# A change to a kernel

A Trainium2 kernel in raw Bass. Each change is traced through the code before it is run; then its result is given, and at the end why.

## The inputs

From the reference program:

~~~python
D_MODEL = 1024
BATCH = 1
SEQ = 512
DEPTH = 2
PLE_DIM = 256
MLA_HEADS = 8
MLA_NOPE = 64
MLA_ROPE = 32
MLA_V = 64
MLA_QK = MLA_NOPE + MLA_ROPE
MLA_Q_LORA = 384
MLA_KV_LORA = 128
ROPE_THETA = 10000.0
Q_BLOCK = 128
FNET_GROUPS = 4
GQA_Q_HEADS = 8
GQA_KV_HEADS = 2
GQA_GROUP = GQA_Q_HEADS // GQA_KV_HEADS
GQA_HEAD_DIM = 64
WINDOW = 128
WIN_BLOCK = 128
FFN_DIM = -(-8 * D_MODEL // (3 * 256)) * 256
RMS_EPS = 1e-6
IN_SPLITS = (MLA_Q_LORA, MLA_KV_LORA, MLA_ROPE,
             GQA_Q_HEADS * GQA_HEAD_DIM, GQA_KV_HEADS * GQA_HEAD_DIM, GQA_KV_HEADS * GQA_HEAD_DIM,
             D_MODEL, D_MODEL, D_MODEL)
IN_COLS = sum(IN_SPLITS)
HEAD_DIM = 64
A_HEADS = 8
B_HEADS = 4
DILATED_CONFIGS = ((128, 1), (512, 4), (2048, 16))
MAX_WINDOW = 2048
A_WIDTH = A_HEADS * HEAD_DIM
B_QK_WIDTH = B_HEADS * 2 * HEAD_DIM
B_V_WIDTH = B_HEADS * 2 * HEAD_DIM
ATTN_IN = 3 * A_WIDTH + 2 * B_QK_WIDTH + B_V_WIDTH
ATTN_OUT = A_WIDTH + B_V_WIDTH
LRU_WIDTH = D_MODEL
def setup_inputs(seed=0):
    out = dict(first_inputs(seed))
    for name, value in second_inputs(seed + 1).items():
        if name != "x":
            out[name + "_2"] = value
    return out
def setup_inputs(seed=0):
    import zlib
    import numpy as np
    out = dict(_drawn_inputs(seed))
    spreads = {}
    factors = {'mla_q_norm': 4.023,
     'gqa_sink': 5.316,
     'attn_norm_2': 6.695,
     'a_q_norm_2': 8.0,
     'a_k_norm_2': 8.0,
     'b_q_norm_2': 8.0,
     'b_k_norm_2': 8.0,
     'b_sub_norm_2': 8.0,
     'b_lam_q1_2': 7.848,
     'b_lam_k1_2': 8.0,
     'rec_norm_2': 8.0,
     'rec_conv_b_2': 5.307,
     'rec_gate_a_b_2': 58.297,
     'rec_gate_x_b_2': 56.971,
     'ffn_norm_2': 5.825,
     'ffn_conv_b_2': 8.0}
    for name, (base, spread) in spreads.items():
        noise = np.random.default_rng([zlib.crc32(name.encode()), seed]).standard_normal(out[name].shape)
        drawn = base * np.exp(spread * noise) if base else spread * noise
        out[name] = __import__('jax').numpy.asarray(drawn.astype(out[name].dtype))
    for name, factor in factors.items():
        out[name] = (out[name] * factor).astype(out[name].dtype)
    return out
~~~

## The kernel

This version passes the check below. Parts that the changes do not touch are left out, as marked.

~~~python
from contextlib import ExitStack
import numpy as np
import concourse.bass as bass
from concourse import mybir
P = 128
SEQ = 512
ST = SEQ // P
DM = 1024
DT = DM // P
LAYERS = 2
FFN1 = 2816
FT1 = FFN1 // P
# ... lines 13 to 55 left out
    at, n = {}, 0
# ... lines 57 to 67 left out
        at[name] = n
# ... lines 69 to 129 left out
class Stage:
    def __init__(self, kind, reps, units, tiles, per, *, u0, t0, base, rb=None, width=0, where=None, src=None, dst=None,
                 gain=None, n=0, stat=False, y=None, gy=None, t=0, made=None, kt=0, first=False, last=False, op=0, mode=None,
                 heads=0, comps=1, out=None, l=0, proj=None, rope=None, qk=None, att=None, norm=None, taps=0, ahead=None, put_off=False):
        self.kind, self.reps, self.units, self.tiles, self.per = kind, reps, units, tiles, per
        self.u0, self.t0, self.base = u0, t0, base
        self.rb, self.width, self.where = rb, width, where
        self.src, self.dst, self.gain, self.n, self.stat = src, dst, gain, n, stat
# ... lines 138 to 140 left out
        self.norm, self.taps, self.ahead, self.put_off = norm, taps, ahead, put_off
        self.tables, self.halves, self.begun, self.cq = None, False, False, None
    def at(self, signal, k, r=0):
        return self.base.get(signal, 0) + r * self.per.get(signal, 0) + k
    def unit(self, j, r=0):
        return self.u0 + r * self.units + j
    def bank(self, k):
        if self.kind in HOSTS:
            k %= BANKS - 1
        return (self.t0 + k) % BANKS
    def use(self, k, r=0):
        if self.kind in HOSTS:
            n = BANKS - 1
            return (self.t0 + k % n) // BANKS + k // n
        return (self.t0 + k) // BANKS + r * (self.tiles // BANKS)
    def heads_bank(self):
        return (self.t0 + BANKS - 1) % BANKS
    def heads_use(self, g):
        return (self.t0 + BANKS - 1) // BANKS + g
EARLY = set()
def plan():
    steps, count = [], {}
    at = [0, 0]
    def add(kind, reps=1, units=0, tiles=0, per=(), **opt):
        st = Stage(kind, reps, units, tiles, dict(per), u0=at[0], t0=at[1], base=dict(count), **opt)
        at[0] += reps * units
        at[1] += reps * tiles
        for k, v in st.per.items():
            count[k] = count.get(k, 0) + reps * v
        steps.append(st)
        return st
    def norm(rb, width, where="now", ahead=None):
        per = {k: 1 for k in ("norm_summed", "mean_square_ready", "factors_ready")}
        if where != "columns":
            per |= {"factors_spread": 1}
        if where == "inner":
            per |= {"factor_rows_ready": 1}
        return add("norm", per=per, rb=rb, width=width, where=where, ahead=None if ahead is None else early(ahead))
    def early(k):
        EARLY.add(at[0] + k)
        return at[0] + k
# ... lines 182 to 188 stand in the diff
                   ahead={k: early(v) if v >= AHEAD else v for k, v in (ahead or {}).items()})
    def need(kt):
        return count["operand_ready"] - kt
    def branch(kt, src, first, last, op=None, norms=(), reps=4, t=0):
        op, per = need(kt) if op is None else op, {"gate_ready": 2} | ({} if first else {"product_ready": 2})
        if last:
            per |= {"operand_hi_ready": 2, "operand_ready": 2}
        return add("branch", reps, 4, 4, per, kt=kt, src=src, first=first, last=last, op=op, norm=norms, t=t)
    def out_y(src, kt, y, op=None):
        n, op = -(-kt // BLOCKS), need(kt) if op is None else op
        add("zero", per={"sum_cleared": 1})
        return add("out_y", 2, 4 * n, 4, {"square_added": 4}, kt=kt, src=src, y=y, op=op, put_off=True)
    def residual(src, kt, gain):
        n, op = -(-kt // BLOCKS), need(kt)
        per = {}
        if gain:
            add("zero", per={"sum_cleared": 1})
            per = {"operand_hi_ready": 4, "operand_ready": 4, "square_ready": 4, "square_added": 4}
        return add("residual", 2, 4 * n, 4, per, kt=kt, src=src, gain=gain, op=op)
    def attention(mode, groups, out, **opt):
        pairs, host = groups * ST, opt.get("made")
        n = 2 * pairs
        per = {k: n for k in ("scores_ready", "exp_ready", "probs_ready", "probs_turned", "turned_copied")}
        per |= {k: pairs for k in ("neg_max_ready", "inverse_ready", "pair_multiplied")}
        per |= {"operand_hi_ready": 4, "operand_ready": 4}
        per |= {"gqa": {"scores_read": n, "bias_ready": n, "sinks_negated": 1}, "mla": {"max_ready": n},
                "banded": {"scores_read": n, "bias_scaled": DIL_H, "bias_ready": DIL_H + DIFF_H, "lambda_applied": DIFF_H * ST, "group_copied": DIFF_H}}[mode]
        if host is None:
            return add("attention", tiles=8, per=per, mode=mode, heads=groups, out=out, **opt)
        host.att = add("carried", per=per, mode=mode, heads=groups, out=out, **opt)
    tables = add("tables1", per={"table_stepped": 16, "table_looked_up": 9})
    start = add("init", tiles=DT, per={"rows_turned": DT, "dft_hi_ready": 1, "dft_lo_ready": 1})
    for l in range(LAYERS):
        if l == 0:
            operand("X", "H", "norm_mix_pre0", DT, True, made=start, ahead={3: 0, 5: 1, 6: 2, 7: 3})
        else:
            operand("X", "H", f"norm_mix_pre{l}", DT, True, y="YP", gy=f"norm_ple{l - 1}", ahead={1: 3})
        op = need(DT)
# ... lines 227 to 258 left out
        first.norm = norm("Y", DM, "woven")
        operand("X", "H", None, DT, False, y="YH", gy=f"norm_ffn_post{l}", ahead={1: 3})
        add("zero", per={"sum_cleared": 1})
        add("ple", units=9, tiles=12, per={"ple_projected": 3, "product_ready": DT, "square_ready": DT, "square_added": DT}, op=need(DT), made=first, put_off=True)
# ... lines 263 to 293 left out
def build(nc, wall, wnyq, xin, pin, posi, posc, cols, consts, gmask, dft, dftc, dil, lamv, out_):
    with ExitStack() as ctx:
        KB = 1024
        base = [RING]
        def place(name, shape, dt=F32, at=None):
            size = int(np.prod(shape[1:])) * 4
            if at is None:
# ... lines 301 to 306 left out
        X = place("X", [P, DT, SEQ])
        h_at = base[0]
        HH, HL = place("HH", [P, DT, SEQ], F32R), place("HL", [P, DT, SEQ], F32R)
        YH = place("YH", [P, DT, SEQ], at=h_at + 16 * KB)
# ... lines 311 to 320 left out
        SQ, TM = place("SQ", [P, 2, SEQ]), place("TM", [P, 2, SEQ])
        ACC = place("ACC", [P, SEQ])
# ... lines 323 to 335 left out
        LE = place("LE", [P, 2], at=o_at + 16 * KB + 128)
        SUBG = place("SUBG", [P, 1], at=o_at + 16 * KB + 192)
        GQ = place("GQ", [P, 2], at=o_at + 16 * KB + 160)
        SGX = place("SGX", [P, 2, SEQ], at=o_at + 14 * KB)
        LR = place("LR", [P, 4, DT], at=o_at + 16 * KB + 256)
        base[0] = nc.sbuf_usable_end
        def work(name, shape, at, dt=F32):
            return place(name, shape, dt, at=s_at + int(at * KB))
        XROWS = work("XROWS", [P, ST, DM], 0)
        POSI, POSC_I = work("POSI", [P, SEQ], 84, I32), work("POSC_I", [P, ST], 86, I32)
        POSF, POSC = work("POSF", [P, SEQ], 88), work("POSC", [P, ST], 90)
        ANG, TURN = work("ANG", [P, SEQ], 92), work("TURN", [P, SEQ], 94)
        GM, TDRAW = work("GM", [P, 3 * P], 96), work("TDRAW", [P, 2, FGROUP], 32)
        DFT, PG = work("DFT", [P, 2, ST, UH], 28), work("PG", [P, ST, FGROUPS, FGROUP], 37)
        OBH, OBL = work("OBH", [P, DT, UH], 53, F32R), work("OBL", [P, DT, UH], 61.5, F32R)
        WF, WN, NY = work("WF", [P, FOLDED, 2 * FGROUPS * P], 70), work("WN", [P, DM], 78), work("NY", [P, UH], 82)
        MG = work("MG", [P, DT, SEQ], 84)
        CQ, QC, K2 = work("CQ", [P, 4, SEQ], 0), work("QC", [P, 4, SEQ], 10), work("K2", [P, 2, SEQ], 18)
        VCT, VR, KRAW = work("VCT", [P, SEQ], 98), work("VR", [P, ST, P], 26), work("KRAW", [P, SEQ], 8)
        RBQ, RBK = work("RBQ", [P, SEQ], 76), work("RBK", [P, SEQ], 78)
        PT, PTG, BT = work("PT", [P, 4, SEQ], 28), work("PTG", [P, 4, SEQ], 40), work("BT", [P, 2, ST, 3 * P], 28)
        OCR, OCR2, OAR, GT = work("OCR", [P, 2, SEQ], 22), work("OCR2", [P, 1, SEQ], 48), work("OAR", [P, 4, SEQ], 36), work("GT", [P, SEQ], 100)
        CQH, CQL = work("CQH", [P, 4, SEQ], 28, F32R), work("CQL", [P, 4, SEQ], 36, F32R)
        QA, KA, VA = work("QA", [P, MLA_H, SEQ], 10), work("KA", [P, MLA_H, SEQ], 44), work("VA", [P, ST, SEQ], 0)
        OCH, OCL = work("OCH", [P, 4, SEQ], 60, F32R), work("OCL", [P, 4, SEQ], 68, F32R)
        OAH, OAL = work("OAH", [P, 4, SEQ], 60, F32R), work("OAL", [P, 4, SEQ], 68, F32R)
        MGH, MGL = work("MGH", [P, DT, SEQ], 28, F32R), work("MGL", [P, DT, SEQ], 44, F32R)
        F1H, F1L = work("F1H", [P, FT1, SEQ], 0, F32R), work("F1L", [P, FT1, SEQ], 44, F32R)
        POH, POL, PROWS = work("POH", [P, 2, SEQ], 92, F32R), work("POL", [P, 2, SEQ], 96, F32R), work("PROWS", [P, ST, PLE], 88)
        YP = work("YP", [P, DT, SEQ], 16)
        QKV, PT2 = work("QKV", [P, ST, 3 * DM], 0), work("PT2", [P, TURNED, SEQ], 48)
        BT2, SGY = work("BT2", [P, 4, SEQ], 72), work("SGY", [P, 2, SEQ], 96)
        VQ = work("VQ", [P, P], 48)
        O2H, O2L = work("O2H", [P, DT, SEQ], 64, F32R), work("O2L", [P, DT, SEQ], 80, F32R)
        F2H, F2L = work("F2H", [P, FT2, SEQ], 0, F32R), work("F2L", [P, FT2, SEQ], 48, F32R)
        GG, XR = work("GG", [P, DT, SEQ], 0), work("XR", [P, DT, SEQ], 16)
        XRH, XRL = work("XRH", [P, DT, SEQ], 32, F32R), work("XRL", [P, DT, SEQ], 48, F32R)
# ... lines 373 to 378 stand in the diff
        source = {"X": X, "CQ": CQ, "YH": YH, "YP": YP}
        RB = {"X": RBX, "Q": RBQ, "K": RBK}
        ps = [ctx.enter_context(nc.psum_tensor(f"ps{b}", [P, SEQ], F32)) for b in range(8)]
        turn_ps, stat_ps = ps[6:8], ps[7]
        conv_ps = ps[4:8]
        update_ps = ps[4:6]
        raw = [sem(f"raw{s}") for s in range(SLOTS)]
        wt_hi, wt_lo = sem("wt_hi"), sem("wt_lo")
        unit_used = sem("unit_used")
        bank_free = [sem(f"bank_free{b}") for b in range(BANKS)]
        x_in = [sem(f"x_in{h}") for h in range(2)]
        const_in = sem("const_in")
        ld, pos_in, turn_in = sem("ld"), sem("pos_in"), sem("turn_in")
        cst = sem("cst")
        S = {}
        def sig(name):
            if name not in S:
                S[name] = sem(name)
            return S[name]
        for st in STEPS:
            for name in st.per:
                sig(name)
        def repeat(e, st, body, peel=0):
            for r in range(min(peel, st.reps)):
                body(r)
            left = st.reps - peel
            if left == 1:
                body(st.reps - 1)
            elif left > 1:
                with e.Fori(peel, st.reps) as r:
                    body(r)
        def tile_of(t, A):
            return A[:, t, :] if isinstance(t, int) else A[:, bass.ds(t, 1), :].rearrange("p o s -> p (o s)")
        def col(name, t=0):
            c = COL[name] + t
            return COLS[:, c:c + 1] if isinstance(c, int) else COLS[:, bass.ds(c, 1)]
        def spans(mode, t):
# ... lines 416 to 422 left out
        def probs_at(st, q, c=None):
            A, s = (SG, 2 * (q % 3)) if q % 3 < 2 else (SGY if st.mode == "banded" else SGX, 0)
            return A[:, s:s + 2, :] if c is None else A[:, s + c, :]
# ... lines 426 to 450 left out
        def first_of(st):
            return st.made is not None and st.made.kind == "init"
        def on_pool(st, i):
            return st.y is not None and not st.gain and i % 2 == 1
# ... lines 455 to 478 left out
        def _(pe):
# ... lines 480 to 485 left out
            def tile(st, j, k, r, src, kt, k0=0, ready=None, start=True, stop=True):
# ... lines 487 to 491 left out
                for i in range(kt):
                    if ready is not None:
# ... lines 494 to 497 left out
            def norm(st):
                norm_sum(st)
                norm_spread(st)
            def norm_sum(st):
                if st.at("factor_rows_ready", 0) > 0:
                    pe.wait_ge(S["factor_rows_ready"], st.at("factor_rows_ready", 0))
                pe.wait_ge(S["square_added"], st.at("square_added", 0))
                for s in range(ST):
                    mm = pe.matmul(stat_ps[:, s:s + 1], ACC[:, s * P:(s + 1) * P], ONES[:, 0:1], start=True, stop=True)
                mm.then_inc(S["norm_summed"], 1)
# ... lines 508 to 602 left out
            def cq_sums(st, att):
# ... lines 604 to 606 left out
                for x, at in ((ACC[:, :], 0), (SQ[:, 0, :], ST)):
# ... lines 608 to 627 left out
            def proj(st):
                if st.made is None:
# ... lines 630 to 777 left out
                    if q < att.heads * ST:
                        scores(att, q)
                    if q > DEPTH:
                        value_products(att, q - DEPTH - 1)
                    if DEPTH <= q < att.heads * ST + DEPTH:
                        turn(att, q - DEPTH)
                    if r < DT - 2 and part_ < 2:
                        tile_part(st, 2 * r, 2 * r, pair["H"], DT, 4 * part_, 4 * part_ + 4)
                    elif r < DT - 2:
                        tile_part(st, 2 * r + 1, 2 * r + 1, pair[st.src], st.kt, 0, st.kt)
            def out_y(st):
                n = st.units // 4
                def body(r):
                    for j in range(st.units):
                        if st.halves and r == 0:
                            half_tile(st, j, 1)
                            continue
                        k0 = (j % n) * BLOCKS
                        tile(st, j, j // n, r, pair[st.src], min(BLOCKS, st.kt - k0), k0,
                             st.op if isinstance(r, int) and r == 0 and j < n else None, j % n == 0, j % n == n - 1)
                repeat(pe, st, body, 1)
            def part(st, j, k, src, i, start, stop):
                s = st.unit(j) % SLOTS
                return three(ps[st.bank(k)][:, :], (slice(None), s, slice(i * P, i * P + P)), src[0][:, i, :], src[1][:, i, :],
                             start, stop)
            def opened(st, j):
                weights(st.unit(j))
                pe.wait_ge(bank_free[st.bank(j)], st.use(j))
            def opening_slow(st):
                for j in range(3):
                    opened(st, j)
                for i in range(DT + LAG):
                    if i < DT:
                        pe.wait_ge(S["operand_ready"], st.op + i + 1)
                        for j in range(2):
                            mm = part(st, j, j, pair["H"], i, i == 0, i == DT - 1)
                            if i == DT - 1:
                                mm.then_inc(unit_used, 1)
# ... lines 816 to 826 stand in the diff
            def opening_first(st):
                for j in range(4):
                    tile(st, j, j, 0, pair["H"], DT, ready=st.op if j == 0 else None)
                    if j == 1:
                        norm_sum(st.norm)
                    if j == 2:
                        norm_spread(st.norm)
            def opening_fast(st):
                for j in range(2):
                    opened(st, j)
                for i in range(DT):
                    pe.wait_ge(S["operand_ready"], st.op + i + 1)
                    if i == DT // 2:
                        norm_sum(st.norm)
                    if i == DT - 1:
                        norm_spread(st.norm)
                    for j in range(2):
                        mm = part(st, j, j, pair["H"], i, i == 0, i == DT - 1)
                        if i == DT - 1:
                            mm.then_inc(unit_used, 1)
                for j in range(2, 4):
                    tile(st, j, j, 0, pair["H"], DT)
            def loop_h(st):
                def body(r):
                    if isinstance(r, int) and r == 0:
                        (opening_fast if st.norm.ahead is None else opening_slow)(st)
                        return
                    for j in range(4):
                        tile(st, j, j, r, pair["H"], DT)
                repeat(pe, st, body, 1)
            def qkv(st):
                def body(r):
                    first = isinstance(r, int) and r == 0 and st.norm is not None
                    for m in range(st.units // 2):
                        if st.qk is not None and m == 3:
                            for i in range(4):
                                turn_qk(st.qk, i)
                        weights(st.unit(2 * m + 1, r))
# ... lines 865 to 883 left out
            def opening_rows(st, s0):
# ... lines 885 to 898 left out
                norm_sum(st.norm)
# ... lines 900 to 956 left out
            def ple_first(st):
# ... lines 958 to 961 left out
                norm_sum(st.norm)
# ... lines 963 to 1005 left out
        def _(act):
# ... lines 1007 to 1021 left out
                            else 16 * (n // SLOTS + 1))
                act.activation(WHI[:, s, :], WRAW[:, s, :], ACT.Copy).then_inc(wt_hi, 1)
            def square(st, src, i, r=0, done="square_ready", slot=None):
                if st.at("square_added", i - 1) > 0:
                    act.wait_ge(S["square_added"], st.at("square_added", i - 1, r))
                act.activation(SQ[:, i % 2 if slot is None else slot, :], src, ACT.Square)\
                   .then_inc(S[done] if isinstance(done, str) else done, 1)
            def init(st):
                act.dma_start(CONST[:, :], consts).then_inc(const_in, 16)
                act.dma_start(COLS[:, :], cols).then_inc(ld, 16)
                act.wait_ge(ld, 16)
            def turns(st):
                act.wait_ge(turn_in, 16 * TURN_LOADS)
                act.activation(TDH[:, :, :], TDRAW[:, :, :], ACT.Copy).then_inc(S["dft_hi_ready"], 1)
            def angles(st):
                act.wait_ge(S["table_stepped"], st.at("table_stepped", 3))
                for t in range(ST):
                    a, b = spans("gqa", t)
                    act.activation(GD[:, t, 0:(b - a) * P], POSF[:, a * P:b * P], ACT.Abs, bias=POSC[:, t:t + 1])\
                       .then_inc(S["table_looked_up"], 1)
                act.wait_ge(S["table_stepped"], st.at("table_stepped", 11))
                act.activation(SIN[:, :], ANG[:, :], ACT.Sin).then_inc(S["table_looked_up"], 1)
                act.activation(TURN[:, :], ANG[:, :], ACT.Abs).then_inc(S["table_looked_up"], 1)
            def cosines(st):
                act.wait_ge(S["table_stepped"], st.at("table_stepped", 12))
                act.activation(COS[0:MLA_QK, :], TURN[0:MLA_QK, :], ACT.Sin).then_inc(S["table_looked_up"], 1)
                act.activation(COS[MLA_QK:P, :], ANG[MLA_QK:P, :], ACT.Sin).then_inc(S["table_looked_up"], 1)
            def operand(st):
                src, (hi, lo) = source[st.src], pair[st.dst]
                if st.made is not None and st.made.kind == "proj":
                    for k in range(4):
                        act.wait_ge(bank_free[st.made.bank(k)], st.made.use(k) + 1)
                for i in range(st.n):
                    t = st.t + i
                    if st.y:
                        act.wait_ge(S["residual_updated"], st.at("residual_updated", i + 1))
                    if first_of(st):
                        act.wait_ge(bank_free[st.made.bank(i)], st.made.use(i) + 1)
# ... lines 1060 to 1066 stand in the diff
                    for i in range(st.n):
                        square(st, src[:, i, :], i)
            def norm(st):
                if st.ahead is not None:
                    split_early(st.ahead)
                if st.where == "columns":
                    act.wait_ge(S["factors_ready"], st.at("factors_ready", 1))
                if st.where != "inner":
                    return
                act.wait_ge(S["factors_spread"], st.at("factors_spread", 1))
                act.activation(RB[st.rb][:, :], stat_ps[:, :], ACT.Copy).then_inc(S["factor_rows_ready"], 1)
            def fourier(st):
                for part in range(2):
                    act.dma_start(DFT[:, part, :, :], dft[part].rearrange("(s p) n -> p s n", p=P)).then_inc(S["dft_loaded"], 16)
                act.wait_ge(S["nyquist_cleared"], st.at("nyquist_cleared", 2))
                act.dma_start(WN[0:FGROUPS, :], wnyq[st.l]).then_inc(S["nyquist_loaded"], 16)
                for k in range(2 * ST):
                    pair_, s = k // ST, k % ST
                    act.wait_ge(S["channels_transformed"], st.at("channels_transformed", k + 1))
                    act.activation(PG[:, s, 2 * pair_:2 * pair_ + 2, :], ps[st.bank(k)][:, :].rearrange("p (g n) -> p g n", g=2),
                                   ACT.Copy, scale=RC["X"][:, s:s + 1]).then_inc(bank_free[st.bank(k)], 1)
                for i in range(2 * FGROUPS):
                    k = COLS_EVEN + i
                    act.wait_ge(S["tokens_transformed"], st.at("tokens_transformed", i + 1))
                    act.activation(OBH[:, i, :], ps[st.bank(k)][:, 0:UH], ACT.Copy).then_inc(S["operand_hi_ready"], 1)
                k = NYQUIST
                act.wait_ge(S["tokens_transformed"], st.at("tokens_transformed", 9))
                act.activation(NY[0:FGROUPS, :], ps[st.bank(k)][0:FGROUPS, 0:UH], ACT.Copy).then_inc(bank_free[st.bank(k)], 1)
            def fourier_branch(st):
                att = st.att
                for q in range(att.heads * ST + DEPTH + 1):
                    n, odd = divmod(q, 2)
                    if q < att.heads * ST:
                        exponentials(att, q)
                    if DEPTH <= q < att.heads * ST + DEPTH:
                        turned_copies(att, q - DEPTH)
                    if q < 2 * DT:
                        split_of(st, q)
# ... lines 1105 to 1120 left out
            def cq_square(st, i):
# ... lines 1122 to 1125 left out
                dst = ACC[:, :] if i == 0 else SQ[:, (i - 1) % 2, :]
                act.activation(dst, CQ[:, i, :], ACT.Square).then_inc(S["cq_square_ready"], 1)
# ... lines 1128 to 1166 left out
            def proj(st):
                for j in range(11):
                    act.wait_ge(unit_used, st.unit(j))
                    split_of(st, j)
                    if st.tables is not None:
# ... lines 1172 to 1232 left out
            def out_y(st):
                n = st.units // 4
                def body(r):
                    for j in range(st.units):
                        k = j // n
                        act.wait_ge(unit_used, st.unit(j if j % n == n - 1 else j - 1, r) + 1)
                        if j % n == n - 1:
                            act.wait_ge(S["square_added"], st.at("square_added", k - 1, r))
                            act.activation(tile_of(r * 4 + k, source[st.y]), ps[st.bank(k)][:, :], ACT.Copy)
                            act.activation(SQ[:, k % 2, :], ps[st.bank(k)][:, :], ACT.Square).then_inc(bank_free[st.bank(k)], 1)
                        split_of(st, j, r)
                repeat(act, st, body)
            def residual(st):
                n = st.units // 4
                def body(r):
                    for j in range(st.units):
                        k = j // n
                        if j % n == n - 1 and st.gain:
                            act.wait_ge(bank_free[st.bank(k)], st.use(k, r) + 1)
                            act.wait_ge(S["square_added"], st.at("square_added", k - 1, r))
                            t = r * 4 + k
                            act.activation(tile_of(t, HH), tile_of(t, X), ACT.Copy, scale=col(st.gain, t)).then_inc(S["operand_hi_ready"], 1)
                            act.activation(SQ[:, k % 2, :], tile_of(t, X), ACT.Square).then_inc(S["square_ready"], 1)
# ... lines 1256 to 1267 left out
                            act.activation(tile_of(r * 2 + j // 2, F1H), TM[:, j // 2, :], ACT.Copy).then_inc(S["operand_hi_ready"], 1)
# ... lines 1269 to 1286 left out
            def ple(st):
# ... lines 1288 to 1295 left out
                def product_square(n):
                    act.wait_ge(S["product_ready"], st.at("product_ready", n + 1))
                    square(st, YP[:, n, :], n)
# ... lines 1299 to 1310 left out
            def qkv(st):
                def body(r):
                    for m in range(st.units // 2):
# ... lines 1314 to 1327 left out
                        if st.n:
# ... lines 1329 to 1331 left out
                            for n in range(8 * m, 8 * m + 8) if m < 2 else ():
# ... lines 1333 to 1335 left out
                                act.activation(SQ[:, n % 2, :], QKV[:, n % 4, c0:c0 + SEQ], ACT.Square).then_inc(S["qk_square_ready"], 1)
# ... lines 1337 to 1347 left out
            def sub_norm(st):
                for h in range(DIFF_H):
                    act.wait_ge(S["group_copied"], st.att.at("group_copied", h + 1))
                    act.activation(PT2[:, h, :], UB[:, h, :], ACT.Square).then_inc(S["out_square_ready"], 1)
# ... lines 1352 to 1368 left out
                            act.activation(tile_of(r * 2 + j // 2, F2H), SG[:, j, :], ACT.Copy).then_inc(S["operand_hi_ready"], 1)
# ... lines 1370 to 1377 left out
                        act.activation(tile_of(t, XRH), tile_of(t, XR), ACT.Copy).then_inc(S["operand_hi_ready"], 1)
                        split_of(st, j, r)
                repeat(act, st, body)
            def rec_lru(st):
# ... lines 1382 to 1395 left out
                for n in range(DT):
# ... lines 1397 to 1403 left out
                    act.activation(SQ[:, n % 2, :], DECAY[:, n, :], ACT.Square).then_inc(S["decay_squared"], 1)
# ... lines 1405 to 1439 left out
        def _(dve):
# ... lines 1441 to 1464 left out
                c1 = 6.28125
                c2 = float(np.float32(int((2 * np.pi - c1) * 2 ** 20)) / np.float32(2 ** 20))
                c3 = float(np.float32(2 * np.pi - c1 - c2))
                step(dve.tensor_scalar(ANG[:, :], POSF[:, :], INVF[:, 0:1], None, ALU.mult))
                step(dve.tensor_scalar(TURN[:, :], ANG[:, :], float(np.float32(1 / (2 * np.pi))), None, ALU.mult))
                step(dve.tensor_scalar(TURN[:, :], TURN[:, :], magic, None, ALU.add))
                step(dve.tensor_scalar(TURN[:, :], TURN[:, :], magic, None, ALU.subtract))
                for c in (c1, c2, c3):
                    step(dve.scalar_tensor_tensor(ANG[:, :], TURN[:, :], -c, ANG[:, :], ALU.mult, ALU.add))
                step(dve.tensor_scalar(ANG[:, :], ANG[:, :], 3.1415925, -3.1415925, ALU.min, ALU.max))
            def cosines(st):
                dve.wait_ge(S["table_looked_up"], st.at("table_looked_up", ST + 2))
                dve.tensor_scalar(TURN[:, :], TURN[:, :], -1.0, float(np.float32(np.pi / 2)), ALU.mult, ALU.add).then_inc(S["table_stepped"], 1)
                for t in range(ST):
                    a, b = spans("gqa", t)
                    at = (a - t + 1) * P
                    dve.tensor_tensor(GD[:, t, 0:(b - a) * P], GD[:, t, 0:(b - a) * P], GM[:, at:at + (b - a) * P], ALU.add)\
                       .then_inc(S["table_stepped"], 1)
            def operand(st):
                src, (hi, lo) = source[st.src], pair[st.dst]
                if st.y:
                    dve.wait_ge(S["factors_spread"], st.at("factors_spread", 0))
                    dve.wait_ge(S["operand_ready"], st.at("operand_ready", 0))
                for i in range(st.n + 1):
                    if st.y and i < st.n:
                        dve.scalar_tensor_tensor(update_ps[i % 2][:, :], source[st.y][:, i, :], col(st.gy, i), stat_ps[:, :], ALU.mult,
                                                 ALU.mult).then_inc(S["update_ready"], 1)
                        dve.wait_ge(S["update_ready"], st.at("update_ready", i + 1))
                        dve.tensor_tensor(X[:, i, :], X[:, i, :], update_ps[i % 2][:, :], ALU.add).then_inc(S["residual_updated"], 1)
                    if i and not on_pool(st, i - 1):
                        t = st.t + i - 1
                        if i > 1 and on_pool(st, i - 2):
                            dve.wait_ge(S["operand_ready"], st.at("operand_ready", i - 1))
                        dve.wait_ge(S["operand_hi_ready"], st.at("operand_hi_ready", i))
                        h = hi[:, t, :].bitcast(F32)
                        if st.gain:
                            dve.scalar_tensor_tensor(lo[:, t, :], src[:, t, :], col(st.gain, i - 1), h, ALU.mult, ALU.subtract)\
# ... lines 1502 to 1507 stand in the diff
                        dve.wait_ge(S["square_ready"], st.at("square_ready", i + 1))
                        add_square(st, i, 0, i % 2)
            def norm(st):
                dve.wait_ge(S["norm_summed"], st.at("norm_summed", 1))
                if st.at("factor_rows_ready", 0) > 0:
                    dve.wait_ge(S["factor_rows_ready"], st.at("factor_rows_ready", 0))
                dve.tensor_scalar(VAR[:, 0:ST], stat_ps[:, 0:ST], 1.0 / st.width, EPS, ALU.mult, ALU.add).then_inc(S["mean_square_ready"], 1)
            def zero(st):
                dve.memset(ACC[:, :], 0.0).then_inc(S["sum_cleared"], 1)
            def add_square(st, k, r, slot):
                dve.wait_ge(S["square_added"], st.at("square_added", k, r))
                dve.wait_ge(S["sum_cleared"], st.at("sum_cleared", 1 if first_of(st) else 0))
                dve.tensor_tensor(ACC[:, :], ACC[:, :], SQ[:, slot, :], ALU.add).then_inc(S["square_added"], 1)
            def remainder(st, dst, src, k, r, gain=None):
                hi, lo = dst
                dve.wait_ge(S["operand_hi_ready"], st.at("operand_hi_ready", k, r))
                if gain is None:
                    dve.tensor_tensor(lo, src, hi.bitcast(F32), ALU.subtract).then_inc(S["operand_ready"], 1)
                else:
                    dve.scalar_tensor_tensor(lo, src, gain, hi.bitcast(F32), ALU.mult, ALU.subtract).then_inc(S["operand_ready"], 1)
            def fold_of(st, j, r=0):
                n = st.unit(j, r) + AHEAD
                if n in FOLDS:
                    fold(n)
            def fold(n):
                f, s, half_ = FOLDS[n], n % SLOTS, FGROUPS * P
                dve.wait_ge(raw[s], 16 * (n // SLOTS + 1))
                if f >= FOLDED:
                    dve.wait_ge(wt_lo, FOLD_UNITS[f - FOLDED] + 1)
                for part, op in enumerate((ALU.add, ALU.subtract)):
                    dve.tensor_tensor(WF[:, f % FOLDED, part * half_:(part + 1) * half_], WRAW[:, s, 0:half_], WRAW[:, s, half_:2 * half_],
                                      op).then_inc(S["weights_folded"], 1)
            def fourier(st):
                for i in range(2 * FGROUPS):
                    k = COLS_EVEN + i
                    dve.wait_ge(S["operand_hi_ready"], st.at("operand_hi_ready", i + 1))
                    dve.tensor_tensor(OBL[:, i, :], ps[st.bank(k)][:, 0:UH], OBH[:, i, :].bitcast(F32), ALU.subtract)\
# ... lines 1545 to 1618 left out
            def scaled(st, k, r, dst, src=None, rb=None, const=None):
                src = ps[st.bank(k)][:, :] if src is None else src
                rb = RBX[:, :] if rb is None else rb
                if const is None:
# ... lines 1623 to 1642 left out
            def proj(st):
# ... lines 1644 to 1647 left out
                for k in range(len(dst)):
                    fold_of(st, k)
                    if st.tables is not None:
# ... lines 1651 to 1766 left out
            def residual(st):
                n = st.units // 4
                def body(r):
                    for k in range(4):
# ... lines 1771 to 1773 left out
                        if st.gain:
                            remainder(st, (tile_of(t, HH), tile_of(t, HL)), tile_of(t, X), k + 1, r, col(st.gain, t))
                            dve.wait_ge(S["square_ready"], st.at("square_ready", k + 1, r))
# ... lines 1777 to 1796 left out
                    dve.tensor_tensor(POL[:, t, :], ps[st.bank(t)][:, :], POH[:, t, :].bitcast(F32), ALU.subtract).then_inc(S["operand_ready"], 1)
                    dve.wait_ge(S["operand_ready"], st.at("operand_ready", t + 1))
                    dve.engine_nop().then_inc(bank_free[st.bank(t)], 1)
            def ple(st):
                def add_to_sum(n):
                    dve.wait_ge(S["square_ready"], st.at("square_ready", n + 1))
# ... lines 1803 to 1825 left out
            def qkv(st):
                if not st.n:
                    return
                for n in range(16):
                    dve.wait_ge(S["qk_square_ready"], st.at("qk_square_ready", n + 1))
                    dve.tensor_reduce(VQ[:, n * 8:(n + 1) * 8], SQ[:, n % 2, :].rearrange("p (a c) -> p a c", c=HD), AXX, ALU.add)\
# ... lines 1832 to 1898 left out
            def rec_lru(st):
# ... lines 1900 to 1924 left out
                for k in range(DT):
                    dve.wait_ge(S["tanh_ready"], st.at("tanh_ready", k + 1))
                    dve.wait_ge(S["decay_squared"], st.at("decay_squared", k + 1))
                    dve.scalar_tensor_tensor(RT[:, k, :], SQ[:, k % 2, :], 1.0, RT[:, k, :], ALU.add, ALU.mult).then_inc(S["decay_rest_ready"], 1)
# ... lines 1929 to 1940 left out
                    if k:
                        remainder(st, (ROH[:, k - 1, :], ROL[:, k - 1, :]), GG[:, k - 1, :], k, 0)
                remainder(st, (ROH[:, DT - 1, :], ROL[:, DT - 1, :]), GG[:, DT - 1, :], DT, 0)
            does = dict(init=init, operand=operand, norm=norm, zero=zero, fourier=fourier, fourier_branch=fourier_branch, branch=branch, branch_mla=branch_mla, proj=proj,
                        mla_heads=mla_heads, rope=rope, attention=attention, out_y=out_y, residual=residual, swiglu=swiglu,
                        ple_in=ple_in, ple=ple, tables2=tables2, qkv=qkv, qk_norm=qk_norm, sub_norm=sub_norm, zero_u=zero_u,
                        conv_ffn=conv_ffn, rec_conv=rec_conv, rec_lru=rec_lru)
            for st in STEPS:
                if st.kind in does:
                    does[st.kind](st)
        @block.gpsimd
        def _(pool):
            def remainder_of(st, j, r=0):
                n = st.unit(j) + AHEAD
                if isinstance(r, int) and (n + r * st.units >= NU or n + r * st.units in EARLY):
                    return
                s = n % SLOTS
                pool.wait_ge(wt_hi, n + 1 + r * st.units)
                if isinstance(r, int) and n + r * st.units in FOLDS:
                    whole = WF[:, FOLDS[n + r * st.units] % FOLDED, :]
                else:
                    whole = WRAW[:, s, :]
                pool.tensor_tensor(WLO[:, s, :], whole, WHI[:, s, :].bitcast(F32), ALU.subtract).then_inc(wt_lo, 1)
            def init(st):
                pool.wait_ge(cst, 3)
            def fourier(st):
                pool.memset(WN[:, :], 0.0).then_inc(S["nyquist_cleared"], 1)
                pool.memset(NY[:, :], 0.0).then_inc(S["nyquist_cleared"], 1)
            def remainder_early(n):
                pool.wait_ge(wt_hi, n + 1)
                pool.tensor_tensor(WLO[:, n % SLOTS, :], WRAW[:, n % SLOTS, :], WHI[:, n % SLOTS, :].bitcast(F32), ALU.subtract)\
                    .then_inc(wt_lo, 1)
            def units(st):
                def body(r):
                    for j in range(st.units):
                        if not (st.put_off and r == st.reps - 1 and j == st.units - 1):
                            remainder_of(st, j, r)
                last = st.u0 + st.reps * st.units + AHEAD >= NU
# ... lines 1979 to 1987 stand in the diff
                        pool.wait_ge(S["operand_hi_ready"], st.at("operand_hi_ready", i + 1))
                        if i and not on_pool(st, i - 1):
# ... lines 1990 to 2000 stand in the diff
                pool.wait_ge(S["mean_square_ready"], st.at("mean_square_ready", 1))
                pool.tensor_tensor(RC[st.rb][:, 0:ST], VAR[:, 0:ST], NEGH[:, 0:ST], ALU.pow).then_inc(S["factors_ready"], 1)
                if st.where in ("now", "woven"):
                    for late in STEPS[max([0] + [k for k in range(STEPS.index(st)) if STEPS[k].where in ("now", "woven")]):STEPS.index(st)]:
                        if late.put_off:
                            remainder_of(late, late.units - 1, late.reps - 1)
                if st.ahead is not None:
                    remainder_early(st.ahead)
            def bias_tile(st, h, t):
                slope = -float(np.float32(2.0 ** (-8.0 * (h + 1) / GQA_H)))
                w = (spans("gqa", t)[1] - spans("gqa", t)[0]) * P
                pool.tensor_scalar(BT[:, h % 2, t, 0:w], GD[:, t, 0:w], slope, 1.0, ALU.mult, ALU.mult).then_inc(S["bias_ready"], 1)
            def bias_of(st, n):
                slope = -float(np.float32(2.0 ** (-8.0 * (n + 1) / (DIL_H + DIFF_H))))
                g = n // 2 if n < DIL_H else n - DIL_H // 2
                if g >= 2:
                    pool.wait_ge(S["scores_read"], st.at("scores_read", 8 * (g - 1)))
                if n >= DIL_H:
                    pool.tensor_scalar(BT2[:, 2 * (g % 2), :], DIL[:, 2, :], slope, 1.0, ALU.mult, ALU.mult).then_inc(S["bias_ready"], 1)
                    return
                slot = BT2[:, 2 * (g % 2) + n % 2, :]
                pool.tensor_scalar(slot, DIL[:, 0, :], slope, 1.0, ALU.mult, ALU.mult).then_inc(S["bias_scaled"], 1)
                pool.wait_ge(S["bias_scaled"], st.at("bias_scaled", n + 1))
                pool.tensor_tensor(slot, slot, DIL[:, 1, :], ALU.add).then_inc(S["bias_ready"], 1)
            def probs_scaled(st, q):
                g, t = pairs_of(st)[q]
                a, b = spans(st.mode, t)
                if differential(st, g):
                    pool.wait_ge(S["lambda_applied"], st.at("lambda_applied", q - DIL_H // 2 * ST + 1))
                else:
                    pool.wait_ge(S["inverse_ready"], st.at("inverse_ready", q + 1))
                for c in range(2):
                    p, s = probs_at(st, q, c)[:, 0:(b - a) * P], 2 * (q % 3) + c
                    pool.tensor_scalar(p, p, RS[:, s:s + 1], 1.0, ALU.mult, ALU.mult).then_inc(S["probs_ready"], 1)
            def bias_pair(st, q):
                g, t = pairs_of(st)[q]
                if q >= ST:
# ... lines 2038 to 2040 left out
            def fourier_branch(st):
# ... lines 2042 to 2046 left out
                for q in range(att.heads * ST + 1):
# ... lines 2048 to 2051 left out
                    if q in (3, 4):
# ... lines 2053 to 2055 left out
                        pool.tensor_tensor(ACC[:, :], ACC[:, :], SQ[:, q - 3, :], ALU.add).then_inc(S["cq_square_added"], 1)
# ... lines 2057 to 2108 left out
def packed_columns(inputs):
    cols = np.zeros((P, N_COLS), np.float32)
    for name, c in COL.items():
# ... lines 2112 to 2115 left out
        if tap is not None:
# ... lines 2117 to 2167 left out
~~~

## The check

Each version is built for the chip and then run in the instruction-level simulator with its race detector on. The run must end, and the outputs must be finite and agree with the reference within bounds. A version can fail by a data race, a semaphore race, a deadlock, NaN or inf, wrong values, a read of memory that it has not written, or a refusal by the build. The simulator fills memory that was never written with NaN and refuses most reads of bytes that still belong to an earlier tile.

## Change 1, to the kernel above

~~~diff
--- before.py
+++ after.py
@@ -182,7 +182,7 @@
     def operand(src, dst, gain, n, stat, y=None, gy=None, t=0, made=None, ahead=None):
         per = {"operand_hi_ready": n, "operand_ready": n}
         if stat:
-            per |= {"square_ready": n, "sum_cleared": 1, "square_added": n}
+            per |= {"square_ready": n} | ({"square_added": n - 1} if y else {"sum_cleared": 1, "square_added": n})
         if y:
             per |= {"update_ready": n, "residual_updated": n}
         return add("operand", per=per, src=src, dst=dst, gain=gain, n=n, stat=stat, y=y, gy=gy, t=t, made=made,
@@ -373,6 +373,7 @@
         RT, IT = work("RT", [P, DT, SEQ], 64), work("IT", [P, DT, SEQ], 80)
         DECAY = work("DECAY", [P, DT, SEQ], 32)
         ROH, ROL = work("ROH", [P, DT, SEQ], 16, F32R), work("ROL", [P, DT, SEQ], 48, F32R)
+        SQS = work("SQS", [P, DT, SEQ], 52)
         YROWS = work("YROWS", [P, ST, DM], 0)
         pair = {"H": (HH, HL), "OB": (OBH, OBL), "OC": (OCH, OCL), "OA": (OAH, OAL), "MG": (MGH, MGL), "CQ": (CQH, CQL),
                 "F1": (F1H, F1L), "O2": (O2H, O2L), "F2": (F2H, F2L), "RO": (ROH, ROL)}
@@ -816,11 +817,11 @@
                     if i >= LAG:
                         mm = part(st, 2, 2, pair["H"], i - LAG, i == LAG, i == DT + LAG - 1)
                 mm.then_inc(unit_used, 1)
-                if st.norm is not None:
-                    norm_sum(st.norm)
                 opened(st, 3)
                 for i in range(DT):
-                    if i == DT // 2 and st.norm is not None:
+                    if i == 1 and st.norm is not None:
+                        norm_sum(st.norm)
+                    if i == 5 and st.norm is not None:
                         norm_spread(st.norm)
                     mm = part(st, 3, 3, pair["H"], i, i == 0, i == DT - 1)
                 mm.then_inc(unit_used, 1)
@@ -1060,7 +1061,7 @@
                     scale = dict(scale=col(st.gain, i)) if st.gain else {}
                     act.activation(hi[:, t, :], src[:, t, :], ACT.Copy, **scale).then_inc(S["operand_hi_ready"], 1)
                     if st.stat and not first_of(st):
-                        square(st, src[:, t, :], i)
+                        act.activation(SQS[:, i, :], src[:, t, :], ACT.Square).then_inc(S["square_ready"], 1)
                     if i in st.ahead:
                         split_early(st.ahead[i])
                 if first_of(st):
@@ -1502,6 +1503,12 @@
                                .then_inc(S["operand_ready"], 1)
                         else:
                             dve.tensor_tensor(lo[:, t, :], src[:, t, :], h, ALU.subtract).then_inc(S["operand_ready"], 1)
+                if st.stat and not first_of(st):
+                    for i in range(1, st.n):
+                        dve.wait_ge(S["square_ready"], st.at("square_ready", i + 1))
+                        if i > 1:
+                            dve.wait_ge(S["square_added"], st.at("square_added", i - 1))
+                        dve.tensor_tensor(ACC[:, :], SQS[:, 0, :] if i == 1 else ACC[:, :], SQS[:, i, :], ALU.add).then_inc(S["square_added"], 1)
                 if first_of(st):
                     dve.memset(ACC[:, :], 0.0).then_inc(S["sum_cleared"], 1)
                     for i in range(st.n):
@@ -1979,9 +1986,6 @@
                 repeat(pool, st, body, st.reps if last or st.put_off else 1)
             def operand(st):
                 src, (hi, lo) = source[st.src], pair[st.dst]
-                if st.stat and not first_of(st):
-                    pool.memset(ACC[:, :], 0.0).then_inc(S["sum_cleared"], 1)
-                    pool.wait_ge(S["sum_cleared"], st.at("sum_cleared", 1))
                 for i in range(st.n):
                     if on_pool(st, i):
                         t = st.t + i
@@ -1990,11 +1994,6 @@
                             pool.wait_ge(S["operand_ready"], st.at("operand_ready", i))
                         h = hi[:, t, :].bitcast(F32)
                         pool.tensor_tensor(lo[:, t, :], src[:, t, :], h, ALU.subtract).then_inc(S["operand_ready"], 1)
-                    if st.stat and not first_of(st):
-                        pool.wait_ge(S["square_ready"], st.at("square_ready", i + 1))
-                        if i:
-                            pool.wait_ge(S["square_added"], st.at("square_added", i))
-                        pool.tensor_tensor(ACC[:, :], ACC[:, :], SQ[:, i % 2, :], ALU.add).then_inc(S["square_added"], 1)
                     if i in st.ahead:
                         remainder_early(st.ahead[i])
             def norm(st):
~~~

### Trace

1. Hunks in order.
- `operand` planning: with `stat` and `y`, `square_added` is declared `n - 1` times and `sum_cleared` not at all.
- New `SQS`, `[P, DT, SEQ]` F32 at work offset 52 KB: 8 × 512 × 4 = 16 KB, so 52 to 68.
- `opening_slow`: `norm_sum` moves behind `opened(st, 3)` and behind part 0 of unit 3; `norm_spread` moves from i = 4 to i = 5.
- ACT `operand`: the square goes to `SQS[:, i, :]` with no `square_added` wait.
- DVE `operand`: seven adds into `ACC` after the remainder loop.
- Pool `operand`: memset, its wait, and the eight adds are removed.

2. Do the counts match? Layer 0's first operand has `made=start` and no `y`: it declares 8 and 1, and keeps the DVE memset and eight `add_square`. Layer 1's has `y="YP"`, n = 8: it declares 7. DVE i = 1..7 gives 7 increments. ACT still gives eight `square_ready`. The `norm` stage's base therefore includes 7, and `pe.wait_ge(S["square_added"], st.at("square_added", 0))` is met exactly by the last add. A stat operand with neither `y` nor `made=init` would declare 8 and give 7. None is printed; some calls lie in left-out lines.

3. DVE adds by hand, base B for squares and A for adds. i = 1 waits `square_ready` B+2, so both SQS 0 and SQS 1 are written; it writes ACC = SQS0 + SQS1 and does not read old ACC. i = 2 waits B+3 and A+1, which is the first add's completion. i = 4 waits B+5 and A+3. i = 7 waits B+8 and A+6. Every same-engine read-after-write on ACC has its semaphore wait, which the Trainium skill's VectorE page says the DRAIN does not replace. Both inputs are SBUF tensors beginning at partition 0, so the two-quadrant hazard does not arise.

4. Does the first add overwrite ACC while PE still reads it for the earlier norm? With `y`, DVE first does `dve.wait_ge(S["factors_spread"], st.at("factors_spread", 0))`. The spread follows `norm_sum` on PE, and matmuls complete in program order by the TensorE page. Earlier ACC writers were observed by that same PE wait. Closed. A later `zero` memset of ACC is on DVE behind `norm`'s `norm_summed` wait, hence after the new reads.

5. Does dropping `sum_cleared` hurt others? `add_square` waits `st.at("sum_cleared", 0)` for later stages, and that base now omits the operand's increment. Each later `zero` adds its own 1 and declares 1. The levels agree.

6. SQ reuse. ACT's next square in `out_y` waits base + k - 1. For k = 0 this is base - 1, formerly proving that the slot-0 reader had finished. Now the adds of an operand with `y` do not read SQ at all, and earlier SQ readers that raise `square_added` precede the previous norm. With k = 1 the wait is base + 0. No slot is overwritten early.

7. SQS against earlier tenants of 52 to 68: MGL (44–60), OBH and OBL (53–70), F1L (44–88), OCH/OAH (60–76), KA. ACT writes SQS i only after `residual_updated` i+1, whose DVE producer follows `factors_spread`. PE reached that spread after the products that read MGL or F1L. KA and similar intermediates are consumed before those operands become ready. PG reaches 53 (37 + 16) and also precedes. YP is 16–32, HH/HL and X lie outside the work area. No tenant that must survive the operand appears: PROWS is at 88 and POH/POL at 92–100.

8. SQS against later tenants. Could ACT write PG or QKV/PT2, or Pool something else, while DVE still reads SQS? PG uses `RC["X"]`, produced by Pool after `mean_square_ready`, hence after `norm_summed`, hence after all seven adds. Pool's WN (78–82), NY (82) and BT2 (72–80) miss the range. The DMA to DFT is 28–37. DVE's own later writes come behind its `norm_summed` wait, hence after all seven adds. SQS is fully written by ACT before each read, so no NaN fill is seen. The new tensor's end at 68 KB lies below existing work tensors at 100.

9. Pool removal. `remainder_early(st.ahead[i])` now comes sooner, but still waits `wt_hi` n+1, and ACT's split of that unit comes in the same order as before. WLO and WHI of a slot have the same PE reader; the body of `split_early` is left out and unchanged. Pool's `norm` still waits `mean_square_ready`, which transitively includes all squares. For stat operands with gain, `on_pool` is false.

10. `opening_slow`. Part 0 of unit 3 opens an accumulation in `ps[st.bank(3)]`; `norm_sum` then writes `stat_ps` = ps[7] with `start=True`. Is the group's state cleared? By the PSUM page `first_mm` clears only the bank it writes. Tile counts of 4 with `self.tiles // BANKS`, and `update_ps = ps[4:6]`, point to rotating banks 0–3; the constant itself is left out. `opening_fast` already interleaves likewise. Nothing reads bank 3 before its `stop` at i = 7.

11. Can the move deadlock? PE now needs unit 3's weights before `norm_sum`. Unit 3's WLO comes from Pool. If it came from Pool's `norm` (`remainder_early(st.ahead)` after `mean_square_ready`) or from `remainder_of(st, 0)`, it would wait on `norm_sum`: a cycle. In the printed calls, unit 3 is early in the operand: `ahead={1: 3}`, and `{..., 7: 3}` for layer 0. Pool does it at i = 1 or i = 7, before `norm`. Units 0–2 are needed before `norm_sum` in both versions. The put-off remainder of the last `out_y` or `ple` unit is done at the "Y"-type norm before the operand. The `norm` calls with `ahead` are left out; a value equal to unit 3 would duplicate the operand's work. Bank 3's `bank_free` depends on the previous stage's evacuation.

12. Does `norm_sum`'s wait cycle with DVE? DVE's operand waits only `operand_hi_ready`, `square_ready`, its own signals and the previous spread. ACT's wait on residuals comes from DVE, and its early splits keep their order. No wait leads back to the opening's PE work. DVE reads `stat_ps` for updates before the final add, so `norm_sum` cannot collide with that read in ps[7]. At i = 5 `norm_spread` waits for Pool factors, whose chain needs only `norm_sum` at i = 1.

13. Weighing: no printed line yields a fault. The riskiest change is `norm_sum` behind `opened(st, 3)`, closed where printed by `ahead={1: 3}`; the riskiest access is ACT's write to SQS over old operands, closed by the `residual_updated` wait behind `factors_spread`. The remaining doubt is a hang through a left-out `ahead` value or stat operand. The forecast is a pass.

Verdict before the run: it passes the check (chance of passing: 82 in 100).

### Result

The version passed the check. It also gave the right result on a Trainium2 chip.

## Why change 1 passed

A near version failed with a data race:

~~~text
RaceCondition: Single-core race (core 0)
WRITE(HL_51) without proper synchronization with prior op WRITE(YH_52) which is Activation instruction #333, but this WRITE is only synchronized with Activation instructions through #332.
Prior Instruction I-12605 : ACT Activation out=[dt.float32@YH_52_set:[[4096, 128], [1, 512]]] in=[dt.float32@X_49_set:[[4096, 128], [1, 512]], 0, 1, 0] func=ActivationFunctionType.Square  update:S[square_ready]++1
[cut]
~~~

From that version to this one:

~~~diff
--- before.py
+++ after.py
@@ -374,4 +374,5 @@
         DECAY = work("DECAY", [P, DT, SEQ], 32)
         ROH, ROL = work("ROH", [P, DT, SEQ], 16, F32R), work("ROL", [P, DT, SEQ], 48, F32R)
+        SQS = work("SQS", [P, DT, SEQ], 52)
         YROWS = work("YROWS", [P, ST, DM], 0)
         pair = {"H": (HH, HL), "OB": (OBH, OBL), "OC": (OCH, OCL), "OA": (OAH, OAL), "MG": (MGH, MGL), "CQ": (CQH, CQL),
@@ -1061,5 +1062,5 @@
                     act.activation(hi[:, t, :], src[:, t, :], ACT.Copy, **scale).then_inc(S["operand_hi_ready"], 1)
                     if st.stat and not first_of(st):
-                        act.activation(source[st.y][:, i, :], src[:, t, :], ACT.Square).then_inc(S["square_ready"], 1)
+                        act.activation(SQS[:, i, :], src[:, t, :], ACT.Square).then_inc(S["square_ready"], 1)
                     if i in st.ahead:
                         split_early(st.ahead[i])
@@ -1504,10 +1505,9 @@
                             dve.tensor_tensor(lo[:, t, :], src[:, t, :], h, ALU.subtract).then_inc(S["operand_ready"], 1)
                 if st.stat and not first_of(st):
-                    sq = source[st.y]
                     for i in range(1, st.n):
                         dve.wait_ge(S["square_ready"], st.at("square_ready", i + 1))
                         if i > 1:
                             dve.wait_ge(S["square_added"], st.at("square_added", i - 1))
-                        dve.tensor_tensor(ACC[:, :], sq[:, 0, :] if i == 1 else ACC[:, :], sq[:, i, :], ALU.add).then_inc(S["square_added"], 1)
+                        dve.tensor_tensor(ACC[:, :], SQS[:, 0, :] if i == 1 else ACC[:, :], SQS[:, i, :], ALU.add).then_inc(S["square_added"], 1)
                 if first_of(st):
                     dve.memset(ACC[:, :], 0.0).then_inc(S["sum_cleared"], 1)
~~~

The riskiest place is where the eight squares rest until DVE adds them, since the adds now run after the whole remainder loop. This version keeps them in `SQS`, placed by `work(...)` at 52 KB, 8 × 512 × 4 bytes = 16 KB, separate from `HH` and `HL`. Each add waits `square_ready` at i + 1 and, from i = 2, `square_added` at i - 1. An ACT write to `SQS` waits `residual_updated`, which follows `factors_spread`, so the older matmuls are past.

The near version wrote the squares to `source[st.y]`. For `YH` that is `at=h_at + 16 * KB`; `HH` is 16 KB from `h_at`, so `YH` is exactly `HL`. DVE writes `lo[:, t, :]` after `operand_hi_ready`, which ACT raises on the Copy, one instruction before the Square. The message fits: `WRITE(HL_51)` against `YH_52`, the Square being #333 and the wait covering only #332, likely that Copy. Even ordered Square first, the low half would have overwritten a square before the late adds read it (not run).

The deciding rule is from the code: the two names share bytes and the wait covers only the Copy. The message confirms it. The chip also gave the right result with this version.

The trace in hindsight. Step 7 decided it: it keeps `SQS` apart from `HH` and `HL` and orders ACT's writes behind `residual_updated`. Its list of earlier tenants is inexact: `OCH` and `OAH` end at 68 KB (60–76 holds only with `OCL` and `OAL`).

Step 12 is false in "waits only `operand_hi_ready`, `square_ready`, its own signals and the previous spread": an operand with `y` and no gain also makes DVE wait `operand_ready` raised by Pool, first at i = 3. Pool there waits on ACT and on DVE's earlier increment, so no cycle follows.

Step 8 asks about `QKV/PT2` and closes only PG; `QKV` ends at 48 KB, and `TURNED`, which sizes `PT2`, is left out. Step 10 infers the banks without `BANKS`, which is left out. Steps 2 and 11 rest on left-out operand and `ahead` calls; the pass settles those doubts for the simulator, and the chip run gave the right result.

To carry over. When a change parks intermediate results in an existing buffer, compute that buffer's byte range against every operand written meanwhile, and check that the writer's wait covers the parking instruction and not just the one before it.
